# A change to a kernel

A Trainium2 kernel in raw Bass. Each change is traced through the code before it is run; then its result is given, and at the end why.

## The inputs

From the reference program:

~~~python
D_MODEL = 1024
BATCH = 1
SEQ = 256
DEPTH = 4
N_MIXERS = 3
N_MEM = 256
GRID_W = 64
HEAD_DIM = 64
ROPE_THETA = 10000.0
LN_EPS = 1e-5
RMS_EPS = 1e-6
MASK_VALUE = -1e30
FNET_GROUPS = 4
GQA_Q_HEADS = D_MODEL // HEAD_DIM
GQA_KV_HEADS = GQA_Q_HEADS // 4
Q_BLOCK = 128
DIL_PAIRS = ((128, 1), (512, 4), (2048, 16))
DIL_GROUPS = len(DIL_PAIRS)
DIL_HEADS = D_MODEL // HEAD_DIM
DIL_WIDTH = DIL_GROUPS * DIL_HEADS * HEAD_DIM
MEM_HEADS = 4
MEM_WIDTH = MEM_HEADS * HEAD_DIM
BRANCH_WIDTH = D_MODEL
INNER = BRANCH_WIDTH + MEM_WIDTH
TAIL = INNER + MEM_WIDTH
COLS_A = TAIL
COLS_B = GQA_Q_HEADS * HEAD_DIM + 2 * GQA_KV_HEADS * HEAD_DIM + TAIL
COLS_C = 3 * DIL_WIDTH + TAIL
N_LAYERS_A = (DEPTH + 2) // 3
N_LAYERS_B = (DEPTH + 1) // 3
N_LAYERS_C = DEPTH // 3
DEEPNORM_ALPHA = (2.0 * DEPTH) ** 0.25
DEEPNORM_BETA = (8.0 * DEPTH) ** -0.25
DEPTH_2 = 2
CHUNK = 128
D_MIX = D_MODEL
GMLP_HEADS = 4
GMLP_HEAD_DIM = 64
GMLP_W = GMLP_HEADS * GMLP_HEAD_DIM
SSD_HEADS = 6
def setup_inputs(seed=0):
    out = dict(first_inputs(seed))
    for name, value in second_inputs(seed + 1).items():
        if name != "x":
            out[name + "_2"] = value
    return out
def setup_inputs(seed=0):
    import zlib
    import numpy as np
    out = dict(_drawn_inputs(seed))
    spreads = {}
    factors = {'mem': 2.999,
     'w_mem_kv': 2.778,
     'q_norm_g': 8.0,
     'k_norm_g': 8.0,
     'gmlp_v_norm_g_2': 21.351,
     'gmlp_b_s_2': 8.0,
     'ssd_conv_b_2': 2.865,
     'ssd_norm_g_2': 4.023,
     'mla_q_norm_g_2': 8.0,
     'mla_kv_norm_g_2': 8.0,
     'final_norm_g_2': 22.465,
     'norm_mlp_g_2': 2.864}
    for name, (base, spread) in spreads.items():
        noise = np.random.default_rng([zlib.crc32(name.encode()), seed]).standard_normal(out[name].shape)
        drawn = base * np.exp(spread * noise) if base else spread * noise
        out[name] = __import__('jax').numpy.asarray(drawn.astype(out[name].dtype))
    for name, factor in factors.items():
        out[name] = (out[name] * factor).astype(out[name].dtype)
    return out
~~~

## The kernel

This version passes the check below. Parts that the changes do not touch are left out, as marked.

~~~python
from contextlib import ExitStack
import numpy as np
import concourse.bass as bass
from concourse import mybir
F32 = mybir.dt.float32
F32R = mybir.dt.float32r
I32 = mybir.dt.int32
ACT = mybir.ActivationFunctionType
ALU = mybir.AluOpType
AX = mybir.AxisListType
P = 128
S = 256
NB = S // P
D = 1024
KT = D // P
DH = 64
# ... lines 17 to 31 left out
UV = 512
SSD_H = 6
SSD_W = SSD_H * DH
# ... lines 35 to 39 left out
M_H = 6
D_FF = 4096
C_UV, C_Z, C_XBC = 0, UV, UV + SSD_W
# ... lines 43 to 48 left out
SPLIT_SLOTS = 3
# ... lines 50 to 54 left out
def constants():
# ... lines 56 to 66 left out
    upto = (i[:, None] <= i[None, :]).astype(np.float64)
# ... lines 68 to 78 left out
    rc, rs = rope(t // 64, DH // 2)
# ... lines 80 to 101 left out
def build(nc, A, out):
    _, n_kept = constants()
    with ExitStack() as ctx:
# ... lines 105 to 128 left out
        split_t = sb("split_t", [P, 2, 512])
        stat = sb("stat", [P, 512])
        ARENA = 9676
        arena = sb("arena", [P, ARENA])
        bank = [ctx.enter_context(nc.psum_tensor(f"bank{i}", [P, 512], F32)) for i in range(8)]
        def K(name):
            at, n = CONST_AT[name]
            return const[:, at:at + n]
# ... lines 137 to 142 left out
            def at(self, key):
                return self.order.setdefault(key, len(self.order) + 1)
            def after(self, key):
                return self.sem, self.at(key)
            def next(self, key):
                self.made += 1
                assert self.at(key) == self.made, (key, self.at(key), self.made)
                self.unit[key] = len(units) - 1
                return 1
        every = []
        product_done = Steps("product_done")
        act_read = Steps("act_read")
        dve_read = Steps("dve_read")
# ... lines 156 to 191 left out
        xbc_ready = Steps("xbc_ready")
        conv_done = Steps("conv_done")
# ... lines 194 to 204 left out
        vector_step = Steps("vector_step")
# ... lines 206 to 216 left out
        unit_done = {}
        open_unit = {}
# ... lines 219 to 253 left out
        zg = view(3200, NB, SSD_W)
        xbcT = view(4096, 5, S + 3)
        mqT = view(4096, M_H, S)
        xs = view(5632, NB, SSD_W)
        kvtok = view(6400, NB, 768)
        ktok = view(7936, NB, 576)
# ... lines 260 to 265 left out
        decay = const[:, tables_at:tables_at + NB * SSD_H * P].rearrange("p (i t) -> p i t", t=P)
        ws_raw = K("dilated_mask")[:, 0:512].rearrange("p (h s) -> p h s", h=4)
        wsT = K("dilated_mask")[:, 512:1024].rearrange("p (h t) -> p h t", h=4)
        b_tok = view(3968, P)
        x_dec = view(9292, SSD_W)
        assert CONST_AT["mla_cos"][0] >= tables_at + NB * SSD_H * P
        uv = gate[:, 0:4, :].rearrange("p a b -> p (a b)").rearrange("p (b n) -> p b n", b=NB)
        mkvT = gate[:, 4:10, :]
        conv = prob[:, :, :].rearrange("p a b -> p (a b)")[:, 0:1280].rearrange("p (t s) -> p t s", t=5)
        gf = gate[:, 0:4, :].rearrange("p a b -> p (a b)")
        def S_(at, n):
            return stat[:, at:at + n]
# ... lines 278 to 287 left out
        for nm, n in (("mix", 8), ("mlp", 8), ("conv_w", 20), ("conv_b", 5), ("cq", 3), ("ckv", 2), ("ssd", 3), ("bs", 4)):
            col_at[nm] = (n_b, n)
            n_b += 2 * n
        assert n_b == N_COL_B
        def col(nm, l):
            at, n = col_at[nm]
# ... lines 294 to 302 stand in the diff
        LAYERS = [("a", 0), ("b", 0), ("c", 0), ("a", 1)]
        LAYER_NAMES = [f"{k}{j}" for k, j in LAYERS] + [("d0", "mix")]
        BY_SCALAR = [(0, 0), (0, 1), (1, 1)]
        C_SECTIONS = [("qk", 0), ("v", 0), ("qk", 1), ("gates",), ("qk", 2), ("v", 1), ("qk", 3)]
        C_EARLY_GATES = (4, 0, 1, "qm")
# ... lines 308 to 316 left out
        C_BANK = {}
# ... lines 318 to 338 left out
        B_CHUNK_BANK = ((2, 3), (0, 2), (0, 1))
# ... lines 340 to 346 left out
        def _(pe):
            def unit(source):
                u = len(units)
                units.append(source)
                pe.wait_ge(w_split.sem, w_split.at(u))
                slot, (_, kts, n) = u % SPLIT_SLOTS, source
                return u, [w[:, slot, 0:kts * n].rearrange("p (k n) -> p k n", k=kts) for w in (w_hi, w_lo)]
            def mm3(o, lhs, rhs, start, stop):
                nc.tensor.matmul(o, lhs[0], rhs[0], start=start, stop=False)
                nc.tensor.matmul(o, lhs[0], rhs[1], start=False, stop=False)
                return nc.tensor.matmul(o, lhs[1], rhs[0], start=False, stop=stop)
            def hT(k, b=None):
                cols = slice(0, S) if b is None else slice(b * P, (b + 1) * P)
                return h_hi[:, k, cols], h_lo[:, k, cols]
# ... lines 361 to 393 left out
            def token_major(keys, banks, sources, act, reader=act_read, hidden=None, opened=True, closed=True):
                for b in range(NB):
                    if opened and banks[b] in left:
                        pe.wait_ge(*left[banks[b]])
                    left[banks[b]] = reader.after(keys[b])
                o = [bank[banks[b]] for b in range(NB)]
                k0 = 0
                for s, source in enumerate(sources):
                    u, w = unit(source)
                    _, kts, n = source
                    step = kts if hidden is None else 2
                    for k2, b in [(k2, b) for k2 in range(0, kts, step) for b in range(NB)]:
                        last_unit = s == len(sources) - 1
                        for k in range(k2, k2 + step):
                            if hidden is not None and b == 0 and k % 2 == 0:
                                pe.wait_ge(h_ready.sem, h_ready.at((hidden, (k0 + k) // 2)))
                            i = mm3(o[b][:, 0:n], act(k0 + k, b), [a[:, k, :] for a in w],
                                    opened and s == 0 and k == 0, closed and last_unit and k == kts - 1)
                        if k2 + step < kts:
                            continue
                        if last_unit and closed:
                            i.then_inc(product_done.sem, product_done.next(keys[b]))
                        elif b == NB - 1:
                            i.then_inc(product_done.sem, product_done.next(("unit", u)))
                    unit_done[u] = keys[NB - 1] if last_unit and closed else ("unit", u)
                    k0 += kts
# ... lines 420 to 444 left out
            def stream_tiles(L, added, n):
                for j in (2 * n, 2 * n + 1):
# ... lines 447 to 449 left out
                    for b in range(NB):
                        pe.wait_ge(dve_read.sem, dve_read.at((*added, n, b)))
# ... lines 452 to 478 left out
                        m.then_inc(product_done.sem, product_done.next(("unit", u)))
# ... lines 480 to 503 left out
            for li, (kind, j) in enumerate(LAYERS):
# ... lines 505 to 607 left out
                elif kind == "b":
                    w = A["w_in_b"][0]
                    def half_chunk(c, kh):
                        banks = B_CHUNK_BANK[c]
# ... lines 612 to 626 left out
                                    m.then_inc(product_done.sem, product_done.next(("unit", u)))
# ... lines 628 to 734 left out
                else:
                    w = A["w_in_c"][0]
                    def half_chunk(c, i):
                        g, kh = i // 2, i % 2
                        banks = [C_BANK["qk", c, g, b] for b in range(NB)]
# ... lines 740 to 755 left out
                                    m.then_inc(product_done.sem, product_done.next(("unit", u)))
                        unit_done[u] = (L, "p", c, g, 1) if kh == 1 else ("unit", u)
                    def half_values(vh, i):
                        g, kh = i // 2, i % 2
                        banks = [C_BANK["v", vh, g, b] for b in range(NB)]
                        u, (hi, lo) = unit(rows_of(w, kh * 512, 4, 2 * DIL_W + g * D + vh * 512, 512))
                        for b in range(NB):
# ... lines 763 to 770 left out
                            elif b == 1:
                                m.then_inc(product_done.sem, product_done.next(("unit", u)))
# ... lines 773 to 780 left out
                    def pair_scores(q):
# ... lines 782 to 794 left out
                        for n in range(2 if kind == "m" else 3):
                            for par in range(2):
# ... lines 797 to 800 left out
                                else:
                                    c0, c1, ks = ((0, S, slice(0, S)), (S, S + P, qs), (S + P, 512, qs))[n]
# ... lines 803 to 911 left out
            for j in range(4):
                pe.wait_ge(tiles_read.sem, tiles_read.at((L, "zt", j)))
                n = j // 2
                for b in range(NB):
# ... lines 916 to 925 left out
                    elif b == NB - 1:
                        i.then_inc(product_done.sem, product_done.next(("xt", j)))
            for l in range(2):
                L = f"d{l}"
                w = A["w_in_2"][l]
                if l == 1:
                    for n in range(2):
# ... lines 933 to 941 stand in the diff
                    left[b] = reader.after(key)
                    return bank[b]
                def channels(u, n):
                    feature_major((L, "xbc", u), XBC_BANK[u], rows_of(w, 0, KT, C_XBC + u * 256, n), hT, reader=xbc_scaled)
                def row_broadcast():
# ... lines 947 to 952 left out
                def turn_latents(t):
                    for b in range(NB):
                        pe.wait_ge(latent_normal.sem, latent_normal.at((L, "cq" if t < 2 else "ck", b)))
                    a, ks = (cqt[:, :, SSD_H:], ((0, 1), (2,))[t]) if t < 2 else (ckt, (0, 1))
                    transposes((L, "lt", t), LATENT_BANK[t], [a[:, b, k * P:(k + 1) * P] for k in ks for b in range(NB)], r_ready)
                def cumulated():
                    pe.wait_ge(steps_ready.sem, steps_ready.at((L, "dtA")))
                    o = taken(CUM_BANK, dve_read, (L, "cum"))
# ... lines 961 to 974 stand in the diff
                        for b in range(NB):
                            o = taken(QB_BANK[2 * n + b], act_read, (L, "qb", n, b))
                            for k in range(3):
                                if n + b == 0 and k % 2 == 0:
                                    pe.wait_ge(r_ready.sem, r_ready.at((L, "lt", k // 2)))
                                i = mm3(o[:, 0:288], rT(5 + k, b), [a[:, k, n * 288:(n + 1) * 288] for a in wq], k == 0, k == 2)
                            i.then_inc(product_done.sem, product_done.next((L, "qb", n, b)))
                    unit_done[u] = (L, "qb", 1, 1)
                def keys_values():
                    u, wkv = unit(rows_of(A["mla_w_kvb_2"][l], 0, 2, 0, 768))
                    pe.wait_ge(r_ready.sem, r_ready.at((L, "lt", 2)))
                    for n in range(2):
                        for b in range(NB):
                            o = taken(KV_BANK[2 * n + b], act_read, (L, "kv", n, b))
                            for k in range(2):
                                i = mm3(o[:, 0:384], rT(8 + k, b), [a[:, k, n * 384:(n + 1) * 384] for a in wkv], k == 0, k == 1)
                            i.then_inc(product_done.sem, product_done.next((L, "kv", n, b)))
                    unit_done[u] = (L, "kv", 1, 1)
                def turn_channels():
                    pe.wait_ge(xbc_ready.sem, xbc_ready.at(L))
# ... lines 995 to 1006 left out
                def spatial_weights():
                    pe.wait_ge(ws_loaded, 16 * (l + 1))
                    transposes((L, "wst"), WST_BANK, [ws_raw[:, h, :] for h in range(4)], dve_read)
# ... lines 1010 to 1041 left out
                def spatial():
                    pe.wait_ge(gmlp_ready.sem, gmlp_ready.at((L, "v")))
                    pe.wait_ge(dve_read.sem, dve_read.at((L, "wst")))
# ... lines 1045 to 1086 left out
                def mix_out(n, kh, bs=range(NB)):
# ... lines 1088 to 1096 left out
                    for k, b in steps:
# ... lines 1098 to 1105 left out
                        elif k == 3 and b == NB - 1:
                            i.then_inc(product_done.sem, product_done.next(("unit", u)))
# ... lines 1108 to 1112 left out
                proj("ck", CK_BANK, C_CKV, KVR)
                channels(0, 256)
                row_broadcast()
                turn_latents(0)
                turn_latents(1)
                channels(1, 256)
                turn_latents(2)
# ... lines 1120 to 1130 stand in the diff
                for h in range(M_H):
                    dve_read.at((L, "s", h))
                proj_half("uv", UV_BANK, C_UV, UV, 0)
                state()
                within_chunks()
# ... lines 1136 to 1238 left out
        def _(act):
            def round_unit(u):
                _, kts, n = units[u]
                act.wait_ge(w_loaded[u % RAW_SLOTS], 16 * sum(len(units[n][0].shape) - 2 for n in range(u % RAW_SLOTS, u + 1, RAW_SLOTS)))
                if u >= SPLIT_SLOTS:
                    act.wait_ge(product_done.sem, product_done.at(unit_done[u - SPLIT_SLOTS]))
                nc.scalar.activation(w_hi[:, u % SPLIT_SLOTS, 0:kts * n], w_raw[:, u % RAW_SLOTS, 0:kts * n], ACT.Copy).then_inc(w_rounded.sem, w_rounded.next(u))
            def round_weights(key, ahead=SPLIT_SLOTS):
                for u in range(w_rounded.made, min(N_UNITS, product_done.unit[key] + 1 + ahead)):
                    round_unit(u)
            def evac(key, dst, src, func=ACT.Copy, scale=1.0, bias=0.0, ahead=SPLIT_SLOTS):
                round_weights(key, ahead)
                act.wait_ge(product_done.sem, product_done.at(key))
                args = {} if func == ACT.Copy else {"bias": bias}
                nc.scalar.activation(dst, src, func, scale=scale, **args).then_inc(act_read.sem, act_read.next(key))
# ... lines 1254 to 1261 left out
            for j in range(4):
                act.wait_ge(product_done.sem, product_done.at(("mem", "t", j)))
                nc.scalar.activation(flat2(r_hi[:, 2 * j:2 * j + 2, :]), bank[4 + j][:, :], ACT.Copy).then_inc(split_hi.sem, split_hi.next(("mem", j)))
# ... lines 1265 to 1275 left out
            nc.scalar.activation(ident_r[:], ident, ACT.Copy).then_inc(tables_rounded.sem, tables_rounded.next(0))
            evac(("mem", "k"), flat2(mkT[:, :, :]), bank[4][:, :])
            evac(("mem", "v"), flat2(mv[:, :, :]), bank[5][:, :])
            for li, (kind, j) in enumerate(LAYERS):
# ... lines 1280 to 1282 left out
                if kind == "a":
                    def spectrum():
                        for g in range(4):
# ... lines 1286 to 1289 left out
                            nc.scalar.activation(spectra[:, 0, g, 1, :, :], o[:, :, P:0:-1], ACT.Copy).then_inc(spectrum_read.sem, spectrum_read.next((L, "f1", g, 0)))
# ... lines 1291 to 1392 left out
                else:
# ... lines 1394 to 1452 left out
                    def v_section(vh, turned, before):
                        for i in range(6):
                            heads("v", vh, i, turned=(turned, 2) if i == before else None)
                            if i % 2:
                                if (vh, i) == (1, 1):
                                    act.wait_ge(product_done.sem, product_done.at((L, "ao", 1)))
                                for b in range(NB):
# ... lines 1460 to 1462 left out
                                    nc.scalar.activation(cv[:, b, i // 2, :], bank[C_BANK["v", vh, i // 2, b]][:, :], ACT.Copy).then_inc(values_read.sem, values_read.next(key))
# ... lines 1464 to 1467 left out
                    for n, u in enumerate(C_EARLY_GATES):
                        heads("gates", n, turned=(1, 2) if n == 1 else None)
                        if u == "qm":
                            round_weights((L, "qm"), 1)
                            act.wait_ge(product_done.sem, product_done.at((L, "qm")))
                            nc.scalar.activation(flat2(c_qmT), bank[C_BANK["gates", n, 0]][:, :], ACT.Copy, scale=0.125).then_inc(gate_read.sem, gate_read.next((L, "qm")))
# ... lines 1474 to 1477 left out
                    nc.scalar.activation(flat2(gate[:, 8:10, :]), flat2(gate[:, 8:10, :]), ACT.Silu).then_inc(gate_ready.sem, gate_ready.next((L, "early")))
# ... lines 1479 to 1483 left out
                    nc.scalar.activation(flat2(gate[:, 4:6, :]), bank[2][:, :], ACT.Silu).then_inc(gate_read.sem, gate_read.next((L, "gate", 2)))
# ... lines 1485 to 1494 left out
                    nc.scalar.activation(flat2(gate[:, 6:8, :]), flat2(gate[:, 6:8, :]), ACT.Silu).then_inc(gate_ready.sem, gate_ready.next((L, "late")))
# ... lines 1496 to 1505 left out
            def row_squares(squares, a, total, key):
                if square_sum.made:
                    act.wait_ge(square_sum.sem, square_sum.made)
                nc.scalar.activation(squares, a, ACT.Square, accum_out=total).then_inc(square_sum.sem, square_sum.next(key))
# ... lines 1510 to 1512 left out
            for l in range(2):
# ... lines 1514 to 1523 left out
                else:
# ... lines 1525 to 1527 left out
                    for n in range(2):
                        for b in range(NB):
                            act.wait_ge(dve_read.sem, dve_read.at(("d0", "dn", n, b)))
                            half_squares(L, "mix", b, n)
                def half_chunk_read(nm, b, dst, src, func, scale=1.0):
                    evac((L, nm, b), dst, src, func, scale=scale, ahead=2 + b)
# ... lines 1534 to 1536 left out
                def pair_exp(p):
                    for h in (2 * p, 2 * p + 1):
# ... lines 1539 to 1541 left out
                        for b, (c0, c1) in enumerate(((0, P), (P, P + S))):
                            if b == 0:
                                act.wait_ge(row_max.sem, row_max.at((L, h)))
                            else:
                                act.wait_ge(dve_read.sem, dve_read.at((L, "s", h)))
# ... lines 1547 to 1560 left out
                def latent_squares(nm, a, c0, n, s0):
                    for b in range(NB):
                        act.wait_ge(act_read.sem, act_read.at((L, nm, b)))
# ... lines 1564 to 1570 left out
                for b in range(NB):
                    half_chunk_read("ck", b, ckt[:, b, :], bank[CK_BANK[b]][:, 0:KVR], ACT.Identity, S_(8 + b, 1))
                latent_squares("ck", ckt, 0, KV_RANK, 2)
                evac((L, "rms"), masked[:, 0, 0:S], bank[RMS_BANK][:, 0:S])
                latents_hi(0)
                latents_hi(1)
                round_weights((L, "xbc", 1))
                latents_hi(2)
# ... lines 1579 to 1613 stand in the diff
                for m in range(2):
                    ins = nc.scalar.activation(r_hi[:, 2 + m, :], bank[MIXER_BANK[0]][:, m * S:(m + 1) * S], ACT.Identity, scale=col("ssd", l)[:, m:m + 1])
                ins.then_inc(split_hi.sem, split_hi.next((L, "bt", 0)))
                act.wait_ge(product_done.sem, product_done.at((L, "bt", 1)))
                nc.scalar.activation(r_hi[:, 4, :], bank[MIXER_BANK[1]][:, 0:S], ACT.Identity, scale=col("ssd", l)[:, 2:3]).then_inc(split_hi.sem, split_hi.next((L, "bt", 1)))
                pair_exp(0)
                act.wait_ge(product_done.sem, product_done.at((L, "at")))
                nc.scalar.activation(flat2(r_hi[:, 0:2, :]), bank[GATING_BANK][:, :], ACT.Copy).then_inc(split_hi.sem, split_hi.next((L, "at")))
# ... lines 1622 to 1627 left out
                nc.scalar.activation(flat2(r_hi[:, 5:7, :]), bank[HEAD_BANK[0]][:, :], ACT.Copy).then_inc(split_hi.sem, split_hi.next((L, "co", 0)))
                pair_turned(2)
                act.wait_ge(product_done.sem, product_done.at((L, "co", 1)))
                nc.scalar.activation(r_hi[:, 7, :], bank[HEAD_BANK[1]][:, 0:S], ACT.Copy).then_inc(split_hi.sem, split_hi.next((L, "co", 1)))
# ... lines 1632 to 1635 left out
                for n in range(2):
                    for b in range(NB):
                        act.wait_ge(dve_read.sem, dve_read.at((L, "wo", n, b)))
# ... lines 1639 to 1654 left out
            for n in range(2):
                for b in range(NB):
                    act.wait_ge(dve_read.sem, dve_read.at(("d1", "dn", n, b)))
                    half_squares("end", "end", b, n)
        @block.vector
        def _(dve):
            v = nc.vector
            def weights(key, ahead=SPLIT_SLOTS - 1):
                for u in range(w_split.made, min(N_UNITS, product_done.unit[key] + 1 + ahead)):
                    _, kts, n = units[u]
                    s, m = u % SPLIT_SLOTS, kts * n
                    dve.wait_ge(w_rounded.sem, w_rounded.at(u))
                    v.tensor_tensor(w_lo[:, s, 0:m], w_raw[:, u % RAW_SLOTS, 0:m], w_hi[:, s, 0:m].bitcast(F32), ALU.subtract)\
                        .then_inc(w_split.sem, w_split.next(u))
            def product(key, ahead=SPLIT_SLOTS - 1):
                weights(key, ahead)
                dve.wait_ge(product_done.sem, product_done.at(key))
# ... lines 1672 to 1680 left out
            MUL, ADD, SUB = ALU.mult, ALU.add, ALU.subtract
# ... lines 1682 to 1741 left out
            def normal_half(L, src):
                v.tensor_scalar(z[:, 1, 0:512], src, S_(154, 1), S_(9, 1), SUB, MUL).then_inc(rows_normal_v.sem, rows_normal_v.next(L))
            def gated(L, j, key, src, parts=range(3), ahead=SPLIT_SLOTS - 1):
                t, pair = split_t[:, 0, :], slice(2 * j, 2 * j + 2)
                for part in parts:
# ... lines 1747 to 1752 left out
                    else:
                        dve.wait_ge(gated_hi.sem, gated_hi.at((L, j)))
                        v.tensor_tensor(flat2(r_lo[:, pair, :]), t, flat2(r_hi[:, pair, :]).bitcast(F32), SUB).then_inc(r_ready.sem, r_ready.next((L, j)))
# ... lines 1756 to 1777 left out
            v.tensor_tensor(flat2(dft_lo[:, :, :]), const_once, flat2(dft_hi[:, :, :]).bitcast(F32), SUB).then_inc(tables_split.sem, tables_split.next("lo"))
            for li, (kind, j) in enumerate(LAYERS):
# ... lines 1780 to 1898 left out
                else:
# ... lines 1900 to 1928 left out
                    def pair_max(q):
                        kind, _, b = C_PAIRS[q]
                        for par in range(2):
# ... lines 1932 to 1936 left out
                            else:
                                if q >= 2:
                                    product((L, "t", q - 2, par), 0)
                                v.tensor_tensor_reduce(out=c_slot(q, par), in0=bank[4 + par][:, :], in1=mask[:, b, :], scale=-1.0,
                                                       scalar=BIG, op0=ADD, op1=ALU.min, accum_out=S_(16 + 4 * sl, 1)).then_inc(dve_read.sem, dve_read.next((L, "s", q, par)))
# ... lines 1942 to 2000 left out
            def add_rows(key, n, b, o, factor=None):
# ... lines 2002 to 2004 left out
                ins.then_inc(dve_read.sem, dve_read.next(key))
# ... lines 2006 to 2012 left out
            for l in range(2):
# ... lines 2014 to 2016 left out
                def latent(i, nm, a, c0, n):
                    for b in range(NB):
                        dve.wait_ge(square_sum.sem, square_sum.at((L, nm, b)))
                    ts(S_(104 + 2 * i, 2), S_(44 + 2 * i, 2), 1.0 / n, 1e-6, MUL, ADD)
                    rsqrt(S_(108 + 2 * i, 2), S_(104 + 2 * i, 2), S_(112 + 2 * i, 2))
                    for b in range(NB):
                        v.tensor_scalar(a[:, b, c0:c0 + n], a[:, b, c0:c0 + n], S_(108 + 2 * i + b, 1), None, MUL).then_inc(latent_normal.sem, latent_normal.next((L, nm, b)))
# ... lines 2024 to 2031 left out
                def softplus():
# ... lines 2033 to 2041 left out
                    stt(q, q, 1.0, w1, ADD, MUL)
                    ts(val, val, 0.0, None, ALU.max)
                    stt(dt, q, 2.0, val, MUL, ADD)
                    v.tensor_tensor(S_(64, 12).rearrange("p (b h) -> p b h", b=NB), dt.rearrange("p (b h) -> p b h", b=NB), a_neg[:, l, :].unsqueeze(1).to_broadcast([P, NB, SSD_H]), MUL).then_inc(steps_ready.sem, steps_ready.next((L, "dtA")))
                    dve.wait_ge(steps_ready.sem, steps_ready.made)
                kr, kt_, ku = S_(320, 64), S_(384, 64), ckt[:, :, KV_RANK:KVR]
                cos_m = K("mla_cos").rearrange("p (b d) -> p b d", b=NB)
                sin_m = K("mla_sin").rearrange("p (b d) -> p b d", b=NB)
                kr3, kt3 = kr.rearrange("p (b d) -> p b d", b=NB), kt_.rearrange("p (b d) -> p b d", b=NB)
                def rope_key():
                    tt(kr3, ku, cos_m, MUL)
                    for r in range(2):
                        tt(kt3[:, :, 16 * r:16 * r + 16], ku[:, :, 16 - 16 * r:32 - 16 * r], sin_m[:, :, 16 * r:16 * r + 16], MUL)
                    tt(kr, kr, kt_, ADD)
                def scale_channels(u, n):
                    product((L, "xbc", u), 1)
                    dve.wait_ge(act_read.sem, act_read.at((L, "rms")))
                    v.tensor_tensor(xbcT[:, 2 * u:2 * u + n, 3:3 + S], bank[XBC_BANK[u]][:, 0:n * S].rearrange("p (t s) -> p t s", t=n),
                                    masked[:, 0, 0:S].unsqueeze(1).to_broadcast([P, n, S]), MUL).then_inc(xbc_scaled.sem, xbc_scaled.next((L, "xbc", u)))
                cw, cb = col("conv_w", l), col("conv_b", l)
                def convolve(u, tiles):
                    dve.wait_ge(xbc_scaled.sem, xbc_scaled.at((L, "xbc", u)))
                    done = {}
                    for k in (3, 0, 1, 2):
                        for t in tiles:
                            if k == 3:
                                ins = v.tensor_scalar(conv[:, t, :], xbcT[:, t, 3:3 + S], cw[:, 15 + t:16 + t], cb[:, t:t + 1], MUL, ADD)
                            else:
                                dve.wait_ge(vector_step.sem, done[t])
                                ins = v.scalar_tensor_tensor(conv[:, t, :], xbcT[:, t, k:k + S], cw[:, 5 * k + t:5 * k + t + 1], conv[:, t, :], MUL, ADD)
                            if (t, k) == (4, 2):
                                ins.then_inc(conv_done.sem, conv_done.next(L))
                            else:
                                ins.then_inc(vector_step.sem, vector_step.next(vector_step.made))
                                done[t] = vector_step.made
                    dve.wait_ge(vector_step.sem, vector_step.made)
                gains = [col("cq", l)[:, k:k + 1] for k in range(3)] + [col("ckv", l)[:, k:k + 1] for k in range(2)]
                def latents_lo(t):
                    dve.wait_ge(split_hi.sem, split_hi.at((L, "lt", t)))
                    for m in range(1 if t == 1 else 2):
                        k = (0, 2, 3)[t] + m
                        ins = v.scalar_tensor_tensor(r_lo[:, 5 + k, :], bank[LATENT_BANK[t]][:, m * S:(m + 1) * S], gains[k],
                                                     r_hi[:, 5 + k, :].bitcast(F32), MUL, SUB)
                    ins.then_inc(r_ready.sem, r_ready.next((L, "lt", t)))
                cum = S_(464, 24)
                def cumulated():
                    product((L, "cum"))
                    v.tensor_copy(cum, bank[CUM_BANK][:, 0:24]).then_inc(dve_read.sem, dve_read.next((L, "cum")))
                    dve.wait_ge(dve_read.sem, dve_read.made)
# ... lines 2091 to 2104 stand in the diff
                            dve.wait_ge(act_read.sem, act_read.at((L, "qb", n, b)))
                    rot = split_t[:, 0, 0:384].rearrange("p (b h d) -> p b h d", b=NB, h=M_H)
                    qr = [qtok[:, b, :].rearrange("p (h d) -> p h d", h=M_H)[:, :, DH:M_QK] for b in range(NB)]
                    for b in range(NB):
                        for r in range(2):
                            ins = v.tensor_tensor(rot[:, b, :, 16 * r:16 * r + 16], qr[b][:, :, 16 - 16 * r:32 - 16 * r],
                                                  sin_m[:, b, 16 * r:16 * r + 16].unsqueeze(1).to_broadcast([P, M_H, 16]), MUL)
# ... lines 2112 to 2115 left out
                    for b in range(NB):
                        ins = v.tensor_tensor(qr[b], qr[b], rot[:, b, :, :], ADD)
                    ins.then_inc(roped.sem, roped.next((L, "q")))
                def build_keys():
                    for n in range(2):
                        for b in range(NB):
# ... lines 2122 to 2128 stand in the diff
                    dve.wait_ge(exp_small.sem, exp_small.at((L, "end")))
                    tt(S_(490, 6), S_(136, 6), dt[:, 0:6], MUL)
                    dve.wait_ge(act_read.sem, act_read.at((L, "xs", 0)))
                    v.tensor_tensor(x_dec.rearrange("p (h d) -> p h d", h=SSD_H), xs[:, 0, :].rearrange("p (h d) -> p h d", h=SSD_H), S_(490, 6).unsqueeze(2).to_broadcast([P, SSD_H, DH]), MUL).then_inc(state_in.sem, state_in.next(L))
                def skip_rows():
                    for c in range(NB):
                        dve.wait_ge(act_read.sem, act_read.at((L, "xs", c)))
                        ins = v.tensor_tensor(y_b[:, c, :].rearrange("p (h d) -> p h d", h=SSD_H), xs[:, c, :].rearrange("p (h d) -> p h d", h=SSD_H),
                                              d_skip[:, l, :].unsqueeze(2).to_broadcast([P, SSD_H, DH]), MUL)
                    link(ins)
                def chunk_weights():
                    product((L, "cb", 1), 1)
                    for c in range(NB):
                        for g in range(2):
                            dve.wait_ge(exp_seg.sem, exp_seg.at((L, c, g)))
                            for h in range(3):
                                i = c * SSD_H + 3 * g + h
                                ins = v.scalar_tensor_tensor(decay[:, i, :], decay[:, i, :], dt[:, i:i + 1],
                                                             bank[CB_BANK][:, g * S + c * P:g * S + (c + 1) * P], MUL, MUL)
                            ins.then_inc(decay_ready.sem, decay_ready.next((L, c, g)))
                def spatial_weights():
                    product((L, "wst"), 1)
                    v.tensor_tensor(wsT, bank[WST_BANK][:, :].rearrange("p (h t) -> p h t", h=4), K("upto").unsqueeze(1).to_broadcast([P, 4, P]), MUL).then_inc(dve_read.sem, dve_read.next((L, "wst")))
                yf = flat2(y_b)
                def state_rows():
                    t3 = split_t[:, 0, 0:SSD_W]
                    for c in range(NB):
                        product((L, "yd", c), 1)
                        v.tensor_tensor(y_b[:, c, :], y_b[:, c, :], bank[YD_BANK[c]][:, 0:SSD_W], ADD).then_inc(state_read.sem, state_read.next((L, "yd", c)))
                    product((L, "yo", 1), 1)
                    for g in range(2):
                        v.tensor_tensor(t3[:, 192 * g:192 * g + 192].rearrange("p (h d) -> p h d", h=3),
                                        bank[YO_BANK][:, 192 * g:192 * g + 192].rearrange("p (h d) -> p h d", h=3),
                                        S_(142 + 3 * g, 3).unsqueeze(2).to_broadcast([P, 3, DH]), MUL).then_inc(state_read.sem, state_read.next((L, "yo", g)))
                    dve.wait_ge(state_read.sem, state_read.made)
                    tt(y_b[:, 1, :], y_b[:, 1, :], t3, ADD)
                    for b in range(NB):
                        dve.wait_ge(act_read.sem, act_read.at((L, "z", b)))
                    v.tensor_tensor(yf, yf, flat2(zg), MUL).then_inc(z_gated.sem, z_gated.next(L))
                def spatial_norm():
                    for b in range(NB):
                        dve.wait_ge(square_sum.sem, square_sum.at((L, "uv", b)))
# ... lines 2171 to 2181 left out
                        ins = v.scalar_tensor_tensor(uu, og[:, k, :, :], col("bs", l)[:, k:k + 1], uu, ADD, MUL)
                    ins.then_inc(gating_read.sem, gating_read.next((L, "gm")))
                def mixer_norm():
# ... lines 2185 to 2188 left out
                    v.tensor_tensor(y4, y4, S_(500, 4).unsqueeze(2).to_broadcast([P, 4, 192]), MUL).then_inc(mixer_out.sem, mixer_out.next((L, "b")))
                def split_lo(key, dst, src, hi, flow, gain=None):
                    dve.wait_ge(split_hi.sem, split_hi.at(key))
                    if gain is None:
                        v.tensor_tensor(dst, src, hi.bitcast(F32), SUB).then_inc(flow.sem, flow.next(key))
# ... lines 2194 to 2198 left out
                def pair_max(p):
                    for h in (2 * p, 2 * p + 1):
                        product((L, "s", h), 0)
                        o = bank[4 + h % 2]
                        for b, (c0, c1) in enumerate(((0, P), (P, P + S))):
# ... lines 2204 to 2209 left out
                            if b == 1:
                                ins.then_inc(dve_read.sem, dve_read.next((L, "s", h)))
# ... lines 2212 to 2228 left out
                    ts(row[:, 652:664], row[:, 652:664], -1.0, None, MUL)
                link(v.memset(xbcT[:, :, 0:3], 0.0))
                step_inputs()
                weights((L, "ck", 1), 1)
                latent(0, "cq", cqt, SSD_H, Q_RANK)
# ... lines 2234 to 2265 stand in the diff
                pair_max(0)
                gains = [col("ssd", l)[:, k:k + 1] for k in range(3)]
                split_lo((L, "bt", 0), flat2(r_lo[:, 2:4, :]), bank[MIXER_BANK[0]][:, :], flat2(r_hi[:, 2:4, :]), r_ready, gains[0:2])
                split_lo((L, "bt", 1), r_lo[:, 4, :], bank[MIXER_BANK[1]][:, 0:S], r_hi[:, 4, :], r_ready, gains[2:3])
                spatial_gate()
# ... lines 2271 to 2288 left out
                for e in range(8):
                    for u in range(2):
# ... lines 2291 to 2295 left out
                        v.tensor_tensor(flat2(r_lo[:, t0:t0 + 2, :]), f, flat2(r_hi[:, t0:t0 + 2, :]).bitcast(F32), SUB).then_inc(r_ready.sem, r_ready.next((L, "up", e, u)))
# ... lines 2297 to 2323 left out
~~~

## The check

Each version is built for the chip and then run in the instruction-level simulator with its race detector on. The run must end, and the outputs must be finite and agree with the reference within bounds. A version can fail by a data race, a semaphore race, a deadlock, NaN or inf, wrong values, a read of memory that it has not written, or a refusal by the build. The simulator fills memory that was never written with NaN and refuses most reads of bytes that still belong to an earlier tile.

## Change 1, to the kernel above

~~~diff
--- before.py
+++ after.py
@@ -294,9 +294,9 @@
             return col_b[:, at + l * n:at + (l + 1) * n]
         ROW_A_DMAS, ROW_B_DMAS = 4, 8 + 6
         CQ_BANK, CK_BANK, XBC_BANK, RMS_BANK, LATENT_BANK = (4, 5), (6, 7), (0, 1, 2), 3, (4, 5, 6)
-        CUM_BANK, QB_BANK, RC_BANK, KV_BANK, Z_BANK = 7, (3, 4, 5, 0), (1, 2, 6, 7), (3, 4, 5, 0), (1, 2)
-        XS_BANK, CB_BANK, WST_BANK, UV_BANK, ST_BANK, YD_BANK, YO_BANK = (6, 7), 3, 0, (4, 5), 6, (7, 1), 2
-        QT_BANK, KT_BANK, GATING_BANK, MIXER_BANK, HEAD_BANK, MLA_TURN_BANK = (0, 3, 0), (6, 7, 6), 1, (2, 3), (3, 6), (6, 7)
+        CUM_BANK, QB_BANK, RC_BANK, KV_BANK, Z_BANK = 7, (3, 4, 5, 0), (1, 2, 6), (3, 4, 5, 0), (7, 3)
+        XS_BANK, CB_BANK, WST_BANK, UV_BANK, ST_BANK, YD_BANK, YO_BANK = (4, 5), 0, 6, (1, 2), 4, (5, 0), 4
+        QT_BANK, KT_BANK, GATING_BANK, MIXER_BANK, HEAD_BANK, MLA_TURN_BANK = (7, 6, 7), (3, 0, 3), 0, (1, 2), (3, 6), (6, 7)
         block = ctx.enter_context(nc.Block())
         def rows_of(w, k0, kts, c0, n):
             return w[k0:k0 + kts * P, c0:c0 + n].rearrange("(k p) n -> p k n", p=P), kts, n
@@ -933,9 +933,20 @@
                         stream_tiles((L, "mix"), ("d0", "dn"), n)
                 def proj(nm, banks, c0, n, hidden=None):
                     token_major([(L, nm, b) for b in range(NB)], banks, [rows_of(w, kh * 512, 4, c0, n) for kh in range(2)], hT, hidden=hidden)
-                def proj_half(nm, banks, c0, n, kh):
-                    token_major([(L, nm, b) for b in range(NB)], banks, [rows_of(w, kh * 512, 4, c0, n)],
-                                lambda k, b: hT(4 * kh + k, b), opened=kh == 0, closed=kh == 1)
+                def proj_half(nm, banks, c0, n, kh, bs=range(NB)):
+                    if bs[0] == 0:
+                        open_unit[L, nm, kh] = unit(rows_of(w, kh * 512, 4, c0, n))
+                    u, ws = open_unit[L, nm, kh]
+                    for b in bs:
+                        if kh == 0:
+                            taken(banks[b], act_read, (L, nm, b))
+                        for k in range(4):
+                            i = mm3(bank[banks[b]][:, 0:n], hT(4 * kh + k, b), [a[:, k, :] for a in ws], kh + k == 0, kh == 1 and k == 3)
+                        if kh == 1:
+                            i.then_inc(product_done.sem, product_done.next((L, nm, b)))
+                        elif b == NB - 1:
+                            i.then_inc(product_done.sem, product_done.next(("unit", u)))
+                    unit_done[u] = (L, nm, NB - 1) if kh == 1 else ("unit", u)
                 def taken(b, reader, key):
                     if b in left:
                         pe.wait_ge(*left[b])
@@ -961,14 +972,13 @@
                     nc.tensor.matmul(o[:, 0:12], K("upto"), S_(64, 12), start=True, stop=True)
                     nc.tensor.matmul(o[:, 12:24], K("ones"), S_(64, 12), start=True, stop=True).then_inc(product_done.sem, product_done.next((L, "cum")))
                 def decay_rows():
-                    for c in range(NB):
-                        for g in range(2):
-                            o = taken(RC_BANK[2 * c + g], dve_read, (L, "rc", c, g))
-                            for h in range(3):
-                                at = 64 + c * SSD_H + 3 * g + h
-                                i = nc.tensor.matmul(o[:, h * P:(h + 1) * P], stat[:, at:at + 1].to_broadcast([P, P]), K("upto"),
-                                                     start=True, stop=True)
-                            i.then_inc(product_done.sem, product_done.next((L, "rc", c, g)))
+                    for q in range(3):
+                        o = taken(RC_BANK[q], dve_read, (L, "rc", q))
+                        for h in range(4):
+                            at = 64 + 4 * q + h
+                            i = nc.tensor.matmul(o[:, h * P:(h + 1) * P], stat[:, at:at + 1].to_broadcast([P, P]), K("upto"),
+                                                 start=True, stop=True)
+                        i.then_inc(product_done.sem, product_done.next((L, "rc", q)))
                 def queries():
                     u, wq = unit(rows_of(A["mla_w_qb_2"][l], 0, 3, 0, 576))
                     for n in range(2):
@@ -1120,11 +1130,15 @@
                 channels(2, 128)
                 cumulated()
                 queries()
+                keys_values()
+                for key in (("z", 0), ("xs", 0), ("xs", 1)):
+                    act_read.at((L, *key))
+                proj_half("z", Z_BANK, C_Z, SSD_W, 0)
                 decay_rows()
-                keys_values()
-                proj("z", Z_BANK, C_Z, SSD_W)
+                proj_half("z", Z_BANK, C_Z, SSD_W, 1, (0,))
                 turn_channels()
                 inputs_outputs()
+                proj_half("z", Z_BANK, C_Z, SSD_W, 1, (1,))
                 spatial_weights()
                 for key in ("st", ("qt", 0), ("kt", 0)):
                     act_read.at((L, key) if key == "st" else (L, *key))
@@ -1579,35 +1593,37 @@
                 for n in range(2):
                     for b in range(NB):
                         evac((L, "qb", n, b), qtok[:, b, n * 288:(n + 1) * 288], bank[QB_BANK[2 * n + b]][:, 0:288], ahead=2 + n * b)
+                for n in range(2):
+                    for b in range(NB):
+                        key, o = (L, "kv", n, b), bank[KV_BANK[2 * n + b]][:, 0:384].rearrange("p (h d) -> p h d", h=3)
+                        round_weights(key, 2 + n * b)
+                        act.wait_ge(product_done.sem, product_done.at(key))
+                        nc.scalar.activation(ktok[:, b, n * 288:(n + 1) * 288].rearrange("p (h d) -> p h d", h=3)[:, :, 0:DH], o[:, :, 0:DH], ACT.Copy)
+                        nc.scalar.activation(kvtok[:, b, n * 384:(n + 1) * 384].rearrange("p (h d) -> p h d", h=3)[:, :, DH:P], o[:, :, DH:P], ACT.Copy).then_inc(act_read.sem, act_read.next(key))
+                act.wait_ge(conv_done.sem, conv_done.at(L))
+                nc.scalar.activation(xbcT[:, :, 3:3 + S], conv, ACT.Silu).then_inc(xbc_ready.sem, xbc_ready.next(L))
+                half_chunk_read("z", 0, zg[:, 0, :], bank[Z_BANK[0]][:, 0:SSD_W], ACT.Silu, S_(8, 1))
+                act.wait_ge(product_done.sem, product_done.at((L, "xs", 0)))
+                nc.scalar.activation(b_tok, bank[XS_BANK[0]][:, SSD_W:512], ACT.Copy)
+                nc.scalar.activation(xs[:, 0, :], bank[XS_BANK[0]][:, 0:SSD_W], ACT.Copy).then_inc(act_read.sem, act_read.next((L, "xs", 0)))
+                evac((L, "xs", 1), xs[:, 1, :], bank[XS_BANK[1]][:, 0:SSD_W], ahead=2)
                 act.wait_ge(steps_in.sem, steps_in.at((L, "end")))
                 nc.scalar.activation(S_(136, 12), S_(124, 12), ACT.Exp).then_inc(exp_small.sem, exp_small.next((L, "end")))
                 for c in range(NB):
+                    act.wait_ge(dve_read.sem, dve_read.at((L, "rc", c + 1)))
                     for g in range(2):
-                        act.wait_ge(dve_read.sem, dve_read.at((L, "rc", c, g)))
                         d3 = decay[:, c * SSD_H + 3 * g:c * SSD_H + 3 * g + 3, :]
                         nc.scalar.activation(d3, d3, ACT.Exp).then_inc(exp_seg.sem, exp_seg.next((L, c, g)))
-                for n in range(2):
-                    for b in range(NB):
-                        evac((L, "kv", n, b), kvtok[:, b, n * 384:(n + 1) * 384], bank[KV_BANK[2 * n + b]][:, 0:384], ahead=2 + n * b)
-                act.wait_ge(conv_done.sem, conv_done.at(L))
-                nc.scalar.activation(xbcT[:, :, 3:3 + S], conv, ACT.Silu).then_inc(xbc_ready.sem, xbc_ready.next(L))
-                for b in range(NB):
-                    half_chunk_read("z", b, zg[:, b, :], bank[Z_BANK[b]][:, 0:SSD_W], ACT.Silu, S_(8 + b, 1))
-                act.wait_ge(product_done.sem, product_done.at((L, "xs", 0)))
-                nc.scalar.activation(b_tok, bank[XS_BANK[0]][:, SSD_W:512], ACT.Copy)
-                nc.scalar.activation(xs[:, 0, :], bank[XS_BANK[0]][:, 0:SSD_W], ACT.Copy).then_inc(act_read.sem, act_read.next((L, "xs", 0)))
-                evac((L, "xs", 1), xs[:, 1, :], bank[XS_BANK[1]][:, 0:SSD_W])
+                half_chunk_read("z", 1, zg[:, 1, :], bank[Z_BANK[1]][:, 0:SSD_W], ACT.Silu, S_(9, 1))
                 evac((L, "st"), st_sb, bank[ST_BANK][:, 0:192])
                 head_tiles(0)
-                half_chunk_read("uv", 0, uv[:, 0, :], bank[UV_BANK[0]][:, :], ACT.Gelu_apprx_tanh, S_(8, 1))
-                act.wait_ge(act_read.sem, act_read.at((L, "uv", 0)))
-                row_squares(split_t[:, 1, 0:256], uv[:, 0, 256:512], S_(48, 1), (L, "uv", 0))
                 act.wait_ge(z_gated.sem, z_gated.at(L))
                 for g in range(4):
                     row_squares(split_t[:, 1, 0:192], flat2(y_b)[:, 192 * g:192 * g + 192], S_(496 + g, 1), (L, "y", g))
-                half_chunk_read("uv", 1, uv[:, 1, :], bank[UV_BANK[1]][:, :], ACT.Gelu_apprx_tanh, S_(9, 1))
-                act.wait_ge(act_read.sem, act_read.at((L, "uv", 1)))
-                row_squares(split_t[:, 1, 0:256], uv[:, 1, 256:512], S_(49, 1), (L, "uv", 1))
+                for b in range(NB):
+                    half_chunk_read("uv", b, uv[:, b, :], bank[UV_BANK[b]][:, :], ACT.Gelu_apprx_tanh, S_(8 + b, 1))
+                    act.wait_ge(act_read.sem, act_read.at((L, "uv", b)))
+                    row_squares(split_t[:, 1, 0:256], uv[:, b, 256:512], S_(48 + b, 1), (L, "uv", b))
                 head_tiles(1)
                 head_tiles(2)
                 act.wait_ge(product_done.sem, product_done.at((L, "bt", 0)))
@@ -2091,14 +2107,13 @@
                     v.tensor_copy(S_(130, 6), cum[:, 6:12])
                     v.tensor_tensor(S_(124, 6), cum[:, 12:18], cum[:, 0:6], SUB).then_inc(steps_in.sem, steps_in.next((L, "end")))
                 def decay_exponents():
-                    for c in range(NB):
-                        for g in range(2):
-                            product((L, "rc", c, g), 1)
-                            for h in range(3):
-                                i = c * SSD_H + 3 * g + h
-                                ins = v.scalar_tensor_tensor(decay[:, i, :], bank[RC_BANK[2 * c + g]][:, h * P:(h + 1) * P], cum[:, i:i + 1],
-                                                             K("future_st"), SUB, ADD)
-                            ins.then_inc(dve_read.sem, dve_read.next((L, "rc", c, g)))
+                    for q in range(3):
+                        product((L, "rc", q), 1)
+                        for h in range(4):
+                            i = 4 * q + h
+                            ins = v.scalar_tensor_tensor(decay[:, i, :], bank[RC_BANK[q]][:, h * P:(h + 1) * P], cum[:, i:i + 1],
+                                                         K("future_st"), SUB, ADD)
+                        ins.then_inc(dve_read.sem, dve_read.next((L, "rc", q)))
                 def rope_queries():
                     for n in range(2):
                         for b in range(NB):
@@ -2122,7 +2137,6 @@
                             dve.wait_ge(act_read.sem, act_read.at((L, "kv", n, b)))
                     for b in range(NB):
                         kk = ktok[:, b, :].rearrange("p (h d) -> p h d", h=M_H)
-                        v.tensor_copy(kk[:, :, 0:DH], kvtok[:, b, :].rearrange("p (h d) -> p h d", h=M_H)[:, :, 0:DH])
                         ins = v.tensor_copy(kk[:, :, DH:M_QK], kr3[:, b, :].unsqueeze(1).to_broadcast([P, M_H, M_ROPE]))
                     ins.then_inc(roped.sem, roped.next((L, "k")))
                 def chunk_inputs():
@@ -2234,32 +2248,32 @@
                 weights((L, "ck", 1), 2)
                 softplus()
                 weights((L, "ck", 1), 3)
+                rope_key()
                 latent(1, "ck", ckt, 0, KV_RANK)
                 scale_channels(0, 2)
                 latents_lo(0)
                 latents_lo(1)
                 weights((L, "xbc", 0), 3)
-                convolve(0, (0, 1))
                 scale_channels(1, 2)
                 latents_lo(2)
+                scale_channels(2, 1)
                 weights((L, "xbc", 1), 3)
                 cumulated()
+                convolve(0, (0, 1))
+                weights((L, "kv", 1, 1), 1)
                 convolve(1, (2, 3))
-                scale_channels(2, 1)
-                weights((L, "kv", 1, 1), 1)
+                weights((L, "kv", 1, 1), 2)
+                convolve(2, (4,))
                 decay_exponents()
-                convolve(2, (4,))
-                weights((L, "kv", 1, 1), 2)
-                rope_key()
+                weights((L, "z", 0), 1)
+                chunk_inputs()
+                skip_rows()
+                chunk_weights()
+                weights((L, "z", 1), 2)
+                spatial_weights()
+                state_rows()
                 rope_queries()
                 build_keys()
-                weights((L, "z", 1), 1)
-                chunk_inputs()
-                skip_rows()
-                spatial_weights()
-                chunk_weights()
-                weights((L, "z", 1), 2)
-                state_rows()
                 weights((L, "uv", 1), 1)
                 mixer_norm()
                 spatial_norm()
~~~

### Trace

1. The hunks in order.
 - Bank table: RC has three banks (1,2,6). Z=(7,3), XS=(4,5), CB=0, WST=6, UV=(1,2), ST=YO=4, YD=(5,0), and the QT/KT/GATING/MIXER banks also move.
 - `proj_half`: gains `bs`, keeps its unit in `open_unit`, and uses `taken`.
 - `decay_rows`: three groups of four heads, keys `(L,"rc",q)`.
 - PE order: `keys_values` before `decay_rows`. z is split into half 0, half 1 block 0 and half 1 block 1. `act_read` keys z0, xs0, xs1 are registered early.
 - Scalar: kv is written straight into `ktok` and `kvtok`. The exponentials move after xs, and z1 and the uv reads move.
 - `decay_exponents`: four heads per bank.
 - `build_keys`: the copy from `kvtok` is gone.
 - Vector order: `rope_key()` moves up to just before `latent(1, "ck", ...)`. `convolve`, `scale_channels(2, 1)`, `chunk_weights`, `rope_queries` and `build_keys` also move.

2. Banks through z. RMS leaves 3, latents 4, 5, 6, channels 0, 1, 2, cum 7. Queries take 3,4,5,0 and kv takes the same after `act_read` of qb. z half 0 takes 7 (cum, `dve_read`) and 3 (kv 0,0, `act_read`). `decay_rows` takes 1, 2 and 6, left by xbc1, xbc2 and lt2. `taken` waits on `left` each time. The z group in bank 7 stays open while PE writes 1, 2, 6, and the one in bank 3 while PE writes 1, 2, 6, 4, 5, 0, so no other `start=True` clears their bits. That is what the Trainium skill's PSUM page requires, since a first matmul clears a whole bank's bits.

3. `decay_rows` sizes: 4 heads x 128 fp32 = 512 columns, exactly one bank. Indices `4*q+h` are 0..3, 4..7, 8..11, so all twelve are covered. The exponentials wait for `rc, c+1`. For c=0, indices 0..5 lie in q=0,1 and rc 1 covers them. For c=1, indices 6..11 end in q=2 and rc 2 covers them. Closed.

4. `act_read` order. PE registers qb x4, kv x4, z0, xs0, xs1, then z1 inside `proj_half`, then st, qt0, kt0, uv0, uv1. Scalar makes qb, kv, z0, xs0, xs1, z1, st, head tiles 0, uv0, uv1. `assert self.at(key) == self.made` holds over the printed keys. `dve_read` runs cum, rc 0..2, wst on both sides.

5. Units, counted from the first ck unit: ck 0,1; xbc 2,3,4; qb 5; kv 6; z 7,8; uv half 0 is 9. Rounding u needs the product of u-3. At kv(1,1) `ahead` 3 reaches 9, which needs kv(1,1) itself: done. At z0 `ahead` 2 reaches 10, which needs `("unit", 7)`, issued earlier by PE. At xs1 `ahead=2` also stops at 10, so it does not demand unit 8, which ends only after `inputs_outputs`. Vector asks for 7, 8, 9 and 10 no earlier than Scalar can round them. No cycle here.

6. kv writes. `ktok[:, b, n*288:(n+1)*288]` as 3 x 96, columns 0:64, matches `kk` as 6 x 96. `build_keys` fills 64:96. Scalar reads PSUM and writes SBUF, which is legal. The `then_inc` is on the second activation, and the ScalarE queue is strict FIFO by the skill's PSUM page. The views that might share `ktok` bytes are left out.

7. `rope_key` moved. It is printed whole: `tt(kr3, ku, cos_m, MUL)` and then two products from `ku[...]`, with `ku = ckt[:, :, KV_RANK:KVR]` covering both blocks. It contains no wait on Scalar. Who writes `ckt`? Scalar does: `half_chunk_read("ck", b, ckt[:, b, :], bank[CK_BANK[b]][:, 0:KVR], ...)`, signalling `act_read` key `(L,"ck",b)`. Does Vector hold anything that implies this before it reads?

8. Before the change, `rope_key` stood after `latent(1, "ck", ...)`, which waits `square_sum.at((L, "ck", b))`. `latent_squares` waits `act_read.at((L, nm, b))` before squaring, so both blocks were then in. Now `rope_key` precedes that wait.

9. The nearest earlier wait is `weights((L, "ck", 1), 3)`. `product_done.unit` of ck1 is 1, so it runs to u=4 and waits `w_rounded.at(4)`. On Scalar, `evac((L,"ck",1), ..., ahead=2+1)` calls `round_weights(key, 3)` first, which also reaches u=4, and only afterwards waits `product_done` and issues the activation into `ckt[:, 1, :]`. Unit 4's rounding therefore increments `w_rounded` before the block 1 write is even issued. For b=0, `ahead=2` stops at u=3, so the activation into `ckt[:, 0, :]` is issued before unit 4's rounding and is covered by FIFO order. Block 1 is not covered.

10. Could `softplus()` cover it? Its opening lines are left out, but it runs before `weights(..., 3)`, and the printed part waits only on its own `steps_ready`. Its data come from the dt columns beside cq. In the printed Scalar stream after the ck evacuations come the ck squares, the rms evacuation and the latents; nothing there feeds `softplus`. `weights` waits only `w_rounded`. `tt` is a general helper that does not name ck. No printed wait orders the read after the block 1 write.

11. Consequence: Scalar's write of `ckt[:, 1, 256:288]` and Vector's read of the same bytes are concurrent. The Trainium skill's overview calls unsynchronised access to one memory by two engines a real hazard. On timing alone Vector may also read old values, but the race is met as the read happens.

12. Remaining places. `rope_queries` writes `rot` in `split_t[:, 0, 0:384]` after `state_rows` has read `t3` there. Both are on Vector, and the `tt` that reads `t3` feeds the z product before `rope_queries`. The move puts `roped` after the `yo` product. Whether PE turns head pair 0 before `yo` is in lines left out, so a deadlock there can be neither shown nor excluded. YO in bank 4 follows ST's read if it goes through `taken`; that line is left out.

13. Weighing. Bank reuse, ordering, units and decay indexing close on printed lines. The moved `rope_key` loses the only wait that covered `ckt` block 1, and the wait left to it is signalled before that write is issued. The possible cycle through `roped` would come later and is unproven. The forecast is a data race on `ckt` between the Scalar evacuation of ck block 1 and `rope_key`.

Verdict before the run: it fails with a data race (chance of passing: 14 in 100).

### Result

The version failed with a data race.

~~~text
RaceCondition: Single-core race (core 0)
READ(arena) without proper synchronization with prior op WRITE(arena) which is Activation instruction #459, but this READ is only synchronized with Activation instructions through #458.
Prior Instruction I-10247 : ACT Activation wait:S[product_done]>=373 out=[dt.float32@arena_set+9004:[[9676, 128], [1, 288]]] in=[dt.float32@bank7_set:[[512, 128], [1, 288]], 0, dt.float32@stat_set+9:[[512, 128], [1, 1]], 0] func=ActivationFunctionType.Identity  update:S[act_read]++1
Current Instruction I-12800 : DVE TensorTensor out=[dt.float32@stat_set+320:[[512, 128], [1, 64]]] in=[dt.float32@arena_set+8972:[[9676, 128], [288, 2], [1, 32]], dt.float32@const_set+2944:[[4096, 128], [1, 64]]] op=AluOpType.mult  update:S[vector_step]++1
~~~

## Trying a fix

Step 9 found it: the write at `arena_set+9004`, `act_read` update #459, is `ckt` block 1, and DVE I-12800, synchronized through #458, is the first `tt` of `rope_key`. The repair puts `rope_key()` after `latent(1, "ck", ...)`, whose `square_sum` waits already cover both blocks.

~~~diff
--- before.py
+++ after.py
@@ -2249,6 +2249,6 @@
                 softplus()
                 weights((L, "ck", 1), 3)
+                latent(1, "ck", ckt, 0, KV_RANK)
                 rope_key()
-                latent(1, "ck", ckt, 0, KV_RANK)
                 scale_channels(0, 2)
                 latents_lo(0)
~~~

Each `square_sum` wait follows the matching `act_read` wait on Scalar, so both blocks have landed. `latent` writes columns 0:256 and `rope_key` reads the rest. `ktok` from 7936 to 9088 overlaps `ckt` from 8716, but the kv writes wait on products behind `latents_lo(2)`, still after `rope_key`. The open risk is the later `roped` signal: a deadlock if a left-out line makes PE turn heads before `yo`. That is less likely than a pass. Chance of passing: 73 in 100.

The patched version passed the check.

The pass confirms the order through `latent`; it was not run on a chip. The patch cures the fault and gives up only `rope_key` running ahead of `latent(1, ...)`; the call stays earlier than in the kernel. The try's "`act_read` update #459" is a misreading: the message numbers an Activation instruction. The forecast's risk over `roped` rested on left-out lines; no deadlock showed.

## Why change 1 failed

A read on one engine needs a wait that the producing write signals, or that an instruction ordered after it signals. The move left `rope_key` with no such wait for the write of `ckt` block 1; a chip could read stale key columns (not run). In the passing kernel, the waits inside `latent(1, ...)` and those on `(L, "rms")` in `scale_channels`, among others, protected the read.

The trace in hindsight. The forecast was right, and steps 7 to 9 decided it.

Step 13 is false in "loses the only wait that covered `ckt` block 1": in the passing kernel `rope_key` also stood after the calls of `scale_channels`, which wait `act_read.at((L, "rms"))`, a count that Scalar reaches only after both ck evacuations. The move overtook those waits too. Its claim that bank reuse closes on printed lines holds only through z, where step 2 stops: most of the lines in which PE takes the later banks are left out, as step 12 says of YO.

Steps 10 and 12 rested on left-out lines (the opening of `softplus`, the `tt` helper, PE's head order). The message settles the first doubt, and the pass of the patched version settles the possible cycle through `roped`, since the patch leaves the order of `state_rows`, `rope_queries` and `build_keys` alone.

Step 6 left open which views share the bytes of `ktok`. The addresses in the message place `ckt` partly under it, so `rope_key` has to read before the kv evacuations write there. The patched order still does so.

To carry over. When a block is moved ahead of another on the same engine, list the waits inside the blocks it overtakes, and check that a wait left before it is signalled by the producing write or by something ordered after it, not by an instruction issued before that write.
